# A change to a kernel

A Trainium2 kernel in Tile for eight cores. Each change is traced through the code before it is run; then its result is given, and at the end why.

## The inputs

From the reference program:

~~~python
D_MODEL = 1024
BATCH = 1
SEQ = 1024
DEPTH = 1
N_MIXERS = 2
N_HYENA_LAYERS = (DEPTH + N_MIXERS - 1) // N_MIXERS
N_NA_LAYERS = DEPTH // N_MIXERS
GRID_W = 64
RMS_EPS = 1e-6
HY_SHORT_CONV = 3
HY_EMB_DIM = 33
HY_N_BANDS = (HY_EMB_DIM - 1) // 2
HY_FILTER_WIDTH = 64
HY_FAST_DECAY_PCT = 0.3
HY_SLOW_DECAY_PCT = 1.5
HY_DECAY_TARGET = 1e-2
NA_HEADS = 16
NA_HEAD_DIM = D_MODEL // NA_HEADS
NA_KH = 8
NA_KW = 16
FFN_HIDDEN = -(-8 * D_MODEL // (3 * 256)) * 256
kernel_name = "hybrid_hyena_natten_encoder"
_drawn_inputs = setup_float32
def setup_float32(seed: int = 0) -> dict:
    key = jax.random.key(0)
    ks = iter(jax.random.split(key, 40))
    nrm = lambda shape, scale: scale * jax.random.normal(next(ks), shape, jnp.float32)
    D, F, NH, NN = D_MODEL, FFN_HIDDEN, N_HYENA_LAYERS, N_NA_LAYERS
    base_decay = jnp.abs(jnp.linspace(math.log(HY_DECAY_TARGET) / HY_SLOW_DECAY_PCT,
                                      math.log(HY_DECAY_TARGET) / HY_FAST_DECAY_PCT, D, dtype=jnp.float32))
    return {
        "x": nrm((BATCH, SEQ, D), 1.0),
        "norm_mix": 1.0 + nrm((DEPTH, D), 0.02),
        "norm_ffn": 1.0 + nrm((DEPTH, D), 0.02),
        "norm_final": 1.0 + nrm((D,), 0.02),
        "hy_w_in": nrm((NH, D, 3 * D), D ** -0.5),
        "hy_b_in": nrm((NH, 3 * D), 0.02),
        "hy_conv_w": nrm((NH, HY_SHORT_CONV, 3 * D), HY_SHORT_CONV ** -0.5),
        "hy_conv_b": nrm((NH, 3 * D), 0.02),
        "hy_f_w1": nrm((NH, HY_EMB_DIM, HY_FILTER_WIDTH), HY_EMB_DIM ** -0.5),
        "hy_f_b1": nrm((NH, HY_FILTER_WIDTH), 0.02),
        "hy_f_w2": nrm((NH, HY_FILTER_WIDTH, HY_FILTER_WIDTH), HY_FILTER_WIDTH ** -0.5),
        "hy_f_b2": nrm((NH, HY_FILTER_WIDTH), 0.02),
        "hy_f_w3": nrm((NH, HY_FILTER_WIDTH, HY_FILTER_WIDTH), HY_FILTER_WIDTH ** -0.5),
        "hy_f_b3": nrm((NH, HY_FILTER_WIDTH), 0.02),
        "hy_f_freq": 1.0 + nrm((NH, HY_FILTER_WIDTH), 0.02),
        "hy_f_wout": nrm((NH, HY_FILTER_WIDTH, 2 * D), HY_FILTER_WIDTH ** -0.5),
        "hy_decay": base_decay * (1.0 + nrm((NH, 2, D), 0.05)),
        "hy_skip": nrm((NH, D), 0.5),
        "hy_w_out": nrm((NH, D, D), D ** -0.5),
        "hy_b_out": nrm((NH, D), 0.02),
        "na_w_qkv": nrm((NN, D, 3 * D), D ** -0.5),
        "na_b_qkv": nrm((NN, 3 * D), 0.02),
        "na_rpb": nrm((NN, NA_HEADS, 2 * NA_KH - 1, 2 * NA_KW - 1), 0.02),
        "na_w_o": nrm((NN, D, D), D ** -0.5),
        "na_b_o": nrm((NN, D), 0.02),
        "ffn_w_gate": nrm((DEPTH, D, F), D ** -0.5),
        "ffn_w_up": nrm((DEPTH, D, F), D ** -0.5),
        "ffn_w_down": nrm((DEPTH, F, D), F ** -0.5),
    }
def setup_float32(seed=0):
    import zlib
    import numpy as np
    out = dict(_drawn_inputs(seed))
    spreads = {}
    factors = {'norm_mix': 3.148,
     'norm_ffn': 12.898,
     'norm_final': 8.961,
     'hy_b_in': 3.52,
     'hy_conv_b': 3.364,
     'hy_f_b1': 8.0,
     'hy_f_b2': 8.0,
     'hy_f_b3': 8.0,
     'hy_f_freq': 8.0,
     'hy_decay': 3.354,
     'hy_b_out': 22.552}
    for name, (base, spread) in spreads.items():
        noise = np.random.default_rng([zlib.crc32(name.encode()), seed]).standard_normal(out[name].shape)
        drawn = base * np.exp(spread * noise) if base else spread * noise
        out[name] = __import__('jax').numpy.asarray(drawn.astype(out[name].dtype))
    for name, factor in factors.items():
        out[name] = (out[name] * factor).astype(out[name].dtype)
    return out
def setup_inputs():
    return {k: jnp.asarray(v).astype(jnp.bfloat16) for k, v in setup_float32(0).items()}
~~~

## The kernel

This version passes the check below.

~~~python
import numpy as np
import ml_dtypes
from concourse import mybir
import concourse.bass as bass
from concourse.replica_groups import get_cc_xor_peer_info
BF = mybir.dt.bfloat16
F32 = mybir.dt.float32
ACT = mybir.ActivationFunctionType
ALU = mybir.AluOpType
EPS = 1e-6
ALL = [list(range(8))]
TWO_PI = 6.283185
MAGIC = 12582912.0
C8 = ("core_a", "core_b", "hbm")
NF = 4
SETS = ((0, 64), (64, 128))
def input_shard_spec():
    return {
        "hy_decay": (None, None, C8),
        "hy_skip": (None, C8),
        "ffn_w_gate": (None, None, "hbm"),
        "ffn_w_up": (None, None, "hbm"),
        "ffn_w_down": (None, "hbm", None),
    }
def _consts():
    bf = ml_dtypes.bfloat16
    n = np.arange(512)[:, None].astype(np.float64)
    j = np.arange(512)[None, :].astype(np.float64)
    th = np.pi * (2 * n + 1) * (4 * j + 1) / 4096.0
    mp = np.cos(th) + np.sin(th)
    mm = np.cos(th) - np.sin(th)
    perm = np.concatenate([np.arange(0, 512, 2), np.arange(1, 512, 2)])
    th1 = np.pi * (perm[:, None] + 1.0) * (4 * j + 1) / 2048.0
    cc, ss = np.cos(th1), np.sin(th1)
    def chunk(m):
        return m.reshape(4, 128, 512).transpose(1, 0, 2)
    fwd = np.stack([chunk(mp), chunk(mm)], axis=1)
    filt = np.stack([chunk(cc), chunk(ss)], axis=1)
    inv = np.stack([chunk(mp.T), chunk(mm.T)], axis=1)
    pos = np.concatenate([perm + 1, 1023 - perm])
    pos[1023] = 0
    L = 1024
    t = np.linspace(0.0, 1.0, L, dtype=np.float32).astype(np.float64)
    w = 2.0 * np.pi * np.arange(L) / L
    bands = np.linspace(1e-4, 15, 16)
    feat = np.concatenate([t[:, None], np.cos(bands[None] * w[:, None]), -np.sin(bands[None] * w[:, None])], axis=1)
    feat = feat[pos].T
    c0 = np.zeros((128, 592), np.float32)
    c0[0:33, 0:512] = feat[:, 0:512]
    c0[64:97, 0:512] = feat[:, 512:1024]
    c16 = c0[:, 512:528]
    c16[:, 0:8] = -t[pos].reshape(8, 128).T
    p = np.arange(128)
    c16[:, 8] = np.where(p % 2 == 0, 1.0, -1.0)
    c16[:, 9] = -c16[:, 8]
    c16[:, 10] = -0.5
    c0[:, 528:592] = np.eye(128).astype(bf).view(np.float32)
    return dict(
        fwd=np.ascontiguousarray(fwd).astype(bf),
        filt=np.ascontiguousarray(filt).astype(bf),
        inv=np.ascontiguousarray(inv).astype(bf),
        c0=c0,
    )
def kernel(tc, ins, outs):
    nc = tc.nc
    K = _consts()
    dr = {k: nc.inline_tensor(v, name="cst_" + k) for k, v in K.items()}
    out = outs[0]
    class Ordered:
        def __init__(self, eng):
            self.eng = eng
        def __getattr__(self, name):
            f = getattr(self.eng, name)
            return lambda *a, **k: tc.keep_in_program_order(f(*a, **k))
    vec, act, pool, pe = Ordered(nc.vector), Ordered(nc.scalar), Ordered(nc.gpsimd), Ordered(nc.tensor)
    sb = tc.alloc_tile_pool(name="sb", bufs=1)
    tmp = tc.alloc_tile_pool(name="tmp", bufs=2)
    psA = tc.alloc_tile_pool(name="psA", bufs=4, space=bass.MemoryType.PSUM)
    psB = tc.alloc_tile_pool(name="psB", bufs=4, space=bass.MemoryType.PSUM)
    turn = [0]
    def bank(name, shape=(128, 512), dt=F32, pool=None):
        if pool is None:
            turn[0] += 1
            pool = (psA, psB)[turn[0] % 2]
        return pool.tile(list(shape), dt, tag="b", name=name)
    def bankB(name, shape=(128, 512), dt=F32):
        return bank(name, shape, dt, psB)
    share = {
        "y1": "hh", "x1T": "hh", "xr": "ha", "h2X": "E", "aT": "win", "prr": "sq0", "prs": "sq1", "PQ": "muk", "GR": "hm01",
        "x2T": "hm01", "of": "muk", "x2g": "R1", "sq3": "R2", "x1g": "v", "sqT": "sq2", "sq3t": "s", "sq4": "v", "sq5": "x0g", "sq6": "R1", "sq7": "R2",
        "wd0": "filt", "wd1": "fwd", "oall0": "xT0", "oall1": "xT1",
    }
    def T(shape, dt, name):
        return sb.tile(list(shape), dt, name=name, tag=share.get(name, name))
    def after(inst, *deps):
        for d in deps:
            tc.add_manual_dep(inst.ins, d.ins.name, mybir.DependencyInfo(mybir.DependencyClass.Sync, mybir.DependencyReason.DATA), reason="hold")
    def load(out_, in_, *deps):
        d = nc.sync.dma_start(out=out_, in_=in_)
        tc.keep_in_program_order(d)
        after(d, *deps)
        return d
    mm, tr = pe.matmul, pe.transpose
    act.preload_act_table(ACT.Exp)
    dec = T([128, 2, 128], BF, "dec")
    act.dma_start(out=dec[:], in_=ins["hy_decay"][0:1].broadcast_to([128, 2, 128]))
    c16 = T([128, 16], F32, "c16")
    act.dma_start(out=c16[:], in_=dr["c0"][:, 512:528])
    c0 = T([128, 592], F32, "c0")
    act.dma_start(out=c0[:], in_=dr["c0"][:, :])
    w1d = T([112, 64], BF, "w1d")
    vec.memset(w1d[:], 0.0)
    for h in range(2):
        act.dma_start(out=w1d[64 * h:64 * h + 33, :], in_=ins["hy_f_w1"][0])
    rowsM = T([4, 128], BF, "rowsM")
    rowsG = T([8, 128], BF, "rowsG")
    load(rowsG[:], ins["norm_mix"].rearrange("o (c p) -> (o c) p", p=128))
    load(rowsM[3:4, :].rearrange("p (h c) -> p h c", h=2), ins["hy_f_b3"][0:1, :].unsqueeze(1).broadcast_to([1, 2, 64]))
    pid = nc.sync.partition_id()
    ch = bass.ds(pid * 128, 128)
    win = T([128, 8, 3, 128], BF, "win")
    wv = ins["hy_w_in"][0].rearrange("(k p) (g c) -> p k g c", p=128, g=3)
    xT = [T([128, 4, 1024], BF, "xT%d" % i) for i in range(2)]
    xv = ins["x"][0]
    xc = lambda c: xT[c // 4][:, c % 4, :]
    def loadx(i):
        tc.keep_in_program_order(nc.sync.dma_start_transpose(out=xT[i // 2][:, 2 * (i % 2):2 * (i % 2) + 2, :], in_=xv[:, 256 * i:256 * i + 256]))
    load(win[:, :, 2, :], wv[:, :, 2, ch])
    loadx(0)
    loadx(1)
    load(win[:, :, 1, :], wv[:, :, 1, ch])
    loadx(2)
    loadx(3)
    load(win[:, :, 0, :], wv[:, :, 0, ch])
    feat = c0[0:112, 0:512]
    ident = c0[:, 528:592].bitcast(BF)
    sgE = c16[:, 8:9]
    sgO = c16[:, 9:10]
    neg_half = c16[:, 10:11]
    w2d = T([128, 64], BF, "w2d")
    w3d = T([128, 64], BF, "w3d")
    rowsB = T([16, 128], BF, "rowsB")
    rowsL = T([24, 128], BF, "rowsL")
    wout2 = T([128, 2, 128], BF, "wout2")
    warm = T([128, 512], BF, "warm")
    vec.memset(warm[:], 1.0)
    def busy(n):
        pb = bank("pb")
        for _ in range(n):
            mm(pb[:], lhsT=warm[:, 0:128], rhs=warm[:], start=True, stop=True)
    def rowm(i, k):
        pool.dma_start(out=rowsM[i:i + 1, :].rearrange("p (h c) -> p h c", h=2), in_=ins[k][0:1, :].unsqueeze(1).broadcast_to([1, 2, 64]))
    for i, k in enumerate(("hy_f_freq", "hy_f_b1", "hy_f_b2")):
        rowm(i, k)
    for wd_, k in ((w2d, "hy_f_w2"), (w3d, "hy_f_w3")):
        for h in range(2):
            pool.dma_start(out=wd_[64 * h:64 * h + 64, :], in_=ins[k][0])
    mask2 = T([128, 128], BF, "mask2")
    vec.memset(mask2[:], 0.0)
    vec.memset(mask2[0:64, 0:64], 1.0)
    vec.memset(mask2[64:128, 64:128], 1.0)
    ones = T([128, 1], BF, "ones")
    vec.memset(ones[:], 1.0)
    zero8 = T([128, 8], BF, "zero8")
    vec.memset(zero8[:], 0.0)
    busy(9)
    dabs = T([128, 256], F32, "dabs")
    dec2 = dec[:].rearrange("p a b -> p (a b)")
    vec.scalar_tensor_tensor(out=dabs[:], in0=dec2, scalar=-1.0, in1=dec2, op0=ALU.mult, op1=ALU.max)
    E = T([128, 8, 256], BF, "E")
    for c in range(8):
        act.activation(out=E[:, c], in_=dabs[:], func=ACT.Exp, scale=c16[:, c:c + 1])
    act.preload_act_table(ACT.Silu)
    sq = [T([128, 1024], BF, "sq3t" if c == 3 else "sq%d" % c) for c in range(8)]
    def square(c):
        if c in (6,):
            vec.tensor_tensor(out=sq[c][:], in0=xc(c), in1=xc(c), op=ALU.mult)
        elif c in (1,):
            pool.tensor_tensor(out=sq[c][:], in0=xc(c), in1=xc(c), op=ALU.mult)
        else:
            act.activation(out=sq[c][:], in_=xc(c), func=ACT.Square)
    filt = T([128, 2, 4, 512], BF, "filt")
    load(filt[:], dr["filt"][:, :, :, :])
    load(rowsL[0:8, :], ins["norm_ffn"].rearrange("o (c p) -> (o c) p", p=128))
    load(rowsL[8:16, :], ins["norm_final"].rearrange("(c p) -> c p", p=128))
    load(rowsL[16:24, :], ins["hy_b_out"].rearrange("o (c p) -> (o c) p", p=128))
    xO = T([128, 8, 128], BF, "xO")
    for i in range(2):
        load(xO[:, 4 * i:4 * i + 4, :], xT[i][:, :, ch])
    fwd = T([128, 2, 4, 512], BF, "fwd")
    load(fwd[:], dr["fwd"][:, :, :, :])
    inv = T([128, 2, 4, 512], BF, "inv")
    load(inv[:], dr["inv"][:, :, :, :])
    wo = T([128, 8, 1024], BF, "wo")
    wov = ins["hy_w_out"][0].rearrange("(k p) d -> p k d", p=128)
    for i in range(2):
        load(wo[:, 4 * i:4 * i + 4], wov[:, 4 * i:4 * i + 4])
    wgv = ins["ffn_w_gate"][0].rearrange("(k p) f -> p k f", p=128)
    wuv = ins["ffn_w_up"][0].rearrange("(k p) f -> p k f", p=128)
    wdv = ins["ffn_w_down"][0].rearrange("(k p) d -> p k d", p=128)
    gu = []
    def load_gu(q, *deps):
        f0, f1 = 256 * q, min(256 * q + 256, 1408)
        t = T([128, 2, 8, f1 - f0], BF, "gu%d" % q)
        load(t[:, 0], wgv[:, :, f0:f1], *deps)
        load(t[:, 1], wuv[:, :, f0:f1], *deps)
        gu.append(t)
    load_gu(0)
    load_gu(1)
    load_gu(2)
    prM = bankB("prM", (128, 4), BF)
    tr(prM[:], rowsM[:], ident[0:4, 0:4])
    colsM = T([128, 4], F32, "colsM")
    vec.tensor_copy(out=colsM[:], in_=prM[:])
    s1 = T([128, 1], F32, "s1")
    vec.tensor_scalar(out=s1[:], in0=colsM[:, 0:1], scalar1=1.0 / (2 * np.pi), scalar2=None, op0=ALU.mult)
    s2 = T([128, 3], F32, "s2")
    vec.tensor_scalar(out=s2[:], in0=colsM[:, 1:4], scalar1=s1[:], scalar2=None, op0=ALU.mult)
    wf = []
    def wfold(w, p):
        t = T([p, 2, 64], F32, "wf%d" % len(wf))
        vec.tensor_tensor(out=t[:], in0=w[:].unsqueeze(1).broadcast_to([p, 2, 64]), in1=mask2[0:p].rearrange("p (a b) -> p a b", a=2), op=ALU.mult)
        wf.append(t)
    muk = T([128, 2, 512], F32, "muk")
    hm01 = T([128, 2, 512], F32, "hm01")
    h3 = T([128, 512], BF, "h3")
    hin = lambda l, c: feat[:, c] if l == 0 else hm01[:, l - 1, c]
    pm = {}
    def mlp_mm(l):
        for i in range(2):
            c = slice(256 * i, 256 * i + 256)
            pm[i] = bankB("pm%d%d" % (l, i), (128, 256))
            mm(pm[i][:], lhsT=wf[l][:].rearrange("p a b -> p (a b)"), rhs=hin(l, c), start=True, stop=True)
    def mlp_act(l):
        for i in range(2):
            c = slice(256 * i, 256 * i + 256)
            u, k = muk[:, 0, c], muk[:, 1, c]
            vec.tensor_scalar(out=u, in0=pm[i][:], scalar1=s1[:], scalar2=s2[:, l:l + 1], op0=ALU.mult, op1=ALU.add)
            vec.tensor_scalar(out=k, in0=u, scalar1=MAGIC, scalar2=MAGIC, op0=ALU.add, op1=ALU.subtract)
            vec.tensor_tensor(out=u, in0=u, in1=k, op=ALU.subtract)
            act.activation(out=hm01[:, l, c] if l < 2 else h3[:, c], in_=u, func=ACT.Sin, scale=TWO_PI)
    pz = {}
    def inproj(g, c0_, c1_):
        for hf in range(2):
            if c0_ == 0:
                pz[g, hf] = bank("pz%d%d" % (g, hf), pool=psA if g else psB)
            for c in range(c0_, c1_):
                mm(pz[g, hf][:], lhsT=win[:, c, g, :], rhs=xc(c)[:, 512 * hf:512 * hf + 512], start=(c == 0), stop=(c == 7))
    g1c = T([128, 8], BF, "g1c")
    def gain(g, eng, a, b):
        eng.tensor_tensor(out=win[:, a:b, g, :], in0=win[:, a:b, g, :], in1=g1c[:, a:b].unsqueeze(2).broadcast_to([128, b - a, 128]), op=ALU.mult)
    ms1 = T([128, 2, 8], F32, "ms1")
    def stats(i):
        pst = bankB("pst%d" % i, (128, 8))
        mm(pst[:], lhsT=warm[:, 0:128], rhs=zero8[:], start=True, stop=False)
        for c in range(4 * i, 4 * i + 4):
            for b in range(8):
                mm(pst[:, b:b + 1], lhsT=sq[c][:, 128 * b:128 * b + 128], rhs=ones[:], start=False, stop=(c == 4 * i + 3 and b == 7))
        return pst
    def evict_z(g, z):
        for hf in range(2):
            vec.tensor_tensor(out=z[:, 1 + 512 * hf:513 + 512 * hf], in0=pz[g, hf][:], in1=rbc1[:, 512 * hf:512 * hf + 512], op=ALU.mult)
    def conv(g, z):
        pc = []
        for hf in range(2):
            p = bank("pc%d%d" % (g, hf))
            for k in range(3):
                mm(p[:], lhsT=dg[g, k][:], rhs=z[:, 512 * hf + k:512 * hf + k + 512], start=(k == 0), stop=(k == 2))
            pc.append(p)
        return pc
    prG = bankB("prG", (128, 8), BF)
    tr(prG[:], rowsG[:], ident[0:8, 0:8])
    busy(2)
    wfold(w1d, 112)
    vec.tensor_copy(out=g1c[:], in_=prG[:])
    mlp_mm(0)
    gain(2, vec, 0, 4)
    mlp_act(0)
    wfold(w2d, 128)
    chp = bass.ds(nc.gpsimd.partition_id() * 128, 128)
    pool.dma_start(out=rowsB[0:9, :], in_=ins["hy_conv_w"].rearrange("o k (g c) -> (o k g) c", g=3)[:, chp])
    pool.dma_start(out=rowsB[9:12, :], in_=ins["hy_b_in"].rearrange("o (g c) -> (o g) c", g=3)[:, chp])
    pool.dma_start(out=rowsB[12:15, :], in_=ins["hy_conv_b"].rearrange("o (g c) -> (o g) c", g=3)[:, chp])
    pool.dma_start(out=rowsB[15:16, :], in_=ins["hy_skip"][:, :])
    for h in range(2):
        pool.dma_start(out=wout2[64 * h:64 * h + 64], in_=ins["hy_f_wout"][0].rearrange("w (d c) -> w d c", d=2)[:, :, chp])
    gain(2, pool, 4, 8)
    square(1)
    gain(1, pool, 4, 8)
    inproj(2, 0, 2)
    inproj(2, 2, 4)
    mlp_mm(1)
    gain(1, vec, 0, 4)
    square(0)
    mlp_act(1)
    wfold(w3d, 128)
    inproj(1, 0, 4)
    square(2)
    square(3)
    prB = bankB("prB", (128, 16), BF)
    tr(prB[:], rowsB[:], ident[0:16, 0:16])
    colsB = T([128, 16], F32, "colsB")
    vec.tensor_copy(out=colsB[:], in_=prB[:])
    zt = [T([128, 1026], BF, "zt%d" % i) for i in range(3)]
    for g in range(3):
        vec.tensor_scalar(out=zt[g][:, 0:1026:1025], in0=colsB[:, 9 + g:10 + g].broadcast_to([128, 2]), scalar1=-1.0, scalar2=None, op0=ALU.mult)
    cbias = T([128, 3], F32, "cbias")
    vec.tensor_tensor(out=cbias[:], in0=colsB[:, 0:3], in1=colsB[:, 3:6], op=ALU.add)
    vec.tensor_tensor(out=cbias[:], in0=cbias[:], in1=colsB[:, 6:9], op=ALU.add)
    vec.tensor_tensor(out=cbias[:], in0=cbias[:], in1=colsB[:, 9:12], op=ALU.mult)
    vec.tensor_tensor(out=cbias[:], in0=cbias[:], in1=colsB[:, 12:15], op=ALU.add)
    dg = {}
    for g in (2, 1):
        for k in range(3):
            dg[g, k] = T([128, 128], BF, "dg%d%d" % (g, k))
            pool.tensor_scalar(out=dg[g, k][:], in0=ident, scalar1=colsB[:, 3 * k + g:3 * k + g + 1], scalar2=None, op0=ALU.mult)
    gain(0, pool, 0, 8)
    inproj(2, 4, 6)
    inproj(1, 4, 6)
    square(4)
    mlp_mm(2)
    mlp_act(2)
    square(5)
    inproj(2, 6, 8)
    inproj(1, 6, 8)
    pst = stats(0)
    square(6)
    vec.tensor_scalar(out=ms1[:, 0], in0=pst[:], scalar1=1.0 / 1024.0, scalar2=EPS, op0=ALU.mult, op1=ALU.add)
    square(7)
    v = T([128, 1024], BF, "v")
    s = T([128, 1024], BF, "s")
    x0g = T([128, 1024], BF, "x0g")
    pst = stats(1)
    vec.scalar_tensor_tensor(out=ms1[:, 1], in0=pst[:], scalar=1.0 / 1024.0, in1=ms1[:, 0], op0=ALU.mult, op1=ALU.add)
    rs1 = T([128, 8], F32, "rs1")
    pool.tensor_tensor(out=rs1[:], in0=ms1[:, 1], in1=neg_half.broadcast_to([128, 8]), op=ALU.pow)
    identN = T([128, 128], BF, "identN")
    pool.tensor_scalar(out=identN[:], in0=ident, scalar1=-1.0, scalar2=None, op0=ALU.mult)
    for k in range(3):
        dg[0, k] = T([128, 128], BF, "dg0%d" % k)
    p00 = bankB("p00", (128, 1))
    mm(p00[:], lhsT=wout2[64:128, 0, :], rhs=h3[64:128, 511:512], start=True, stop=True)
    h00 = T([128, 1], F32, "h00")
    vec.tensor_copy(out=h00[:], in_=p00[:])
    vec.memset(h3[64:128, 511:512], 0.0)
    hh = T([128, 8, 256], BF, "hh")
    for q in range(4):
        ph = bankB("ph%d" % q, (128, 2, 256))
        for i in range(2):
            c = 2 * q + i
            b0 = 64 * (c // 4)
            mm(ph[:, i, :], lhsT=h3[b0:b0 + 64, 128 * (c % 4):128 * (c % 4) + 128],
               rhs=wout2[b0:b0 + 64].rearrange("p a b -> p (a b)"), start=True, stop=True)
        vec.tensor_tensor(out=hh[:, 2 * q:2 * q + 2, :], in0=ph[:], in1=E[:, 2 * q:2 * q + 2, :], op=ALU.mult)
    rs1h = T([128, 8], BF, "rs1h")
    vec.tensor_copy(out=rs1h[:], in_=rs1[:])
    ha = T([128, 8, 256], BF, "ha")
    prL = bankB("prL", (128, 24), BF)
    tr(prL[:], rowsL[:], ident[0:24, 0:24])
    colsL = T([128, 24], F32, "colsL")
    vec.tensor_copy(out=colsL[:], in_=prL[:])
    g2c, gfc, boc = colsL[:, 0:8], colsL[:, 8:16], colsL[:, 16:24]
    inproj(0, 0, 4)
    rbc1 = T([128, 1024], F32, "rbc1")
    for hf in range(2):
        prb1 = bankB("prb1%d" % hf, (128, 4, 128))
        for b in range(4):
            mm(prb1[:, b, :], lhsT=rs1h[:, 4 * hf + b:4 * hf + b + 1].broadcast_to([128, 128]), rhs=ident, start=True, stop=True)
        act.copy(out=rbc1[:, 512 * hf:512 * hf + 512], in_=prb1[:].rearrange("p a b -> p (a b)"))
    inproj(0, 4, 8)
    act.activation(out=ha[:], in_=hh[:], func=ACT.Abs)
    h00a = T([128, 1], F32, "h00a")
    act.activation(out=h00a[:], in_=h00[:], func=ACT.Abs)
    evict_z(2, zt[2])
    evict_z(1, zt[1])
    RC = T([128, 4, 2, 128], BF, "RC")
    RS = T([128, 4, 2, 128], BF, "RS")
    h0 = hh[:, :, 0:128]
    h1 = hh[:, :, 128:256]
    vec.tensor_tensor(out=RC[:, :, 0, :], in0=h0[:, 0:4], in1=h1[:, 0:4], op=ALU.add)
    pool.tensor_tensor(out=RS[:, :, 1, :], in0=h0[:, 0:4], in1=h1[:, 0:4], op=ALU.subtract)
    pool.tensor_tensor(out=RS[:, :, 0, :], in0=h0[:, 4:8], in1=h1[:, 4:8], op=ALU.add)
    vec.tensor_tensor(out=RC[:, :, 1, :], in0=h0[:, 4:8], in1=h1[:, 4:8], op=ALU.subtract)
    pc = conv(2, zt[2])
    for hf in range(2):
        act.activation(out=v[:, 512 * hf:512 * hf + 512], in_=pc[hf][:], func=ACT.Identity, bias=cbias[:, 2:3])
    pc = conv(1, zt[1])
    vec.scalar_tensor_tensor(out=s[:, 0:512], in0=pc[0][:], scalar=cbias[:, 1:2], in1=v[:, 0:512], op0=ALU.add, op1=ALU.mult)
    vec.scalar_tensor_tensor(out=s[:, 1023:511:-1], in0=pc[1][:], scalar=cbias[:, 1:2], in1=v[:, 512:1024], op0=ALU.add, op1=ALU.mult)
    evict_z(0, zt[0])
    for k in range(3):
        pool.tensor_scalar(out=dg[0, k][:], in0=ident, scalar1=colsB[:, 3 * k:3 * k + 1], scalar2=None, op0=ALU.mult)
    yrecv = T([128, 8, 128], BF, "yrecv")
    h2X = T([128, 2, 8, 128], BF, "h2X")
    prr = T([128, 8, 128], BF, "prr")
    oall = [T([128, 4, 1024], BF, "oall%d" % i) for i in range(2)]
    for o in oall:
        pool.memset(o[:].rearrange("p a b -> p (a b)").bitcast(F32), 0.0)
    GR = T([128, 4, 2, 2, 128], BF, "GR")
    def spectrum(jc):
        js = slice(128 * jc, 128 * jc + 128)
        pg = bank("pg%d" % jc, (128, 2, 2, 128))
        for par in range(2):
            for c in (2 * par, 2 * par + 1):
                mm(pg[:, par], lhsT=filt[:, 0, c, js], rhs=RC[:, c], start=(c == 2 * par), stop=False)
            for c in (2 * par, 2 * par + 1):
                mm(pg[:, par], lhsT=filt[:, 1, c, js], rhs=RS[:, c], start=False, stop=(par == 0 and c == 1))
        mm(pg[:, 1, 0, :], lhsT=warm[:, 0:128], rhs=Dk[:], start=False, stop=True)
        od = tmp.tile([128, 2, 128], F32, tag="od", name="od")
        act.copy(out=od[:], in_=pg[:, 1])
        vec.tensor_tensor(out=GR[:, jc, :, 0, :], in0=pg[:, 0], in1=od[:], op=ALU.add)
        vec.tensor_tensor(out=GR[:, jc, 0, 1, :], in0=od[:, 0], in1=pg[:, 0, 0], op=ALU.subtract)
        vec.tensor_tensor(out=GR[:, jc, 1, 1, :], in0=pg[:, 0, 1], in1=od[:, 1], op=ALU.subtract)
    psum_s = bank("ps_s", (128, 1))
    for c in range(8):
        for d in range(2):
            mm(psum_s[:], lhsT=ha[:, c, 128 * d:128 * d + 128], rhs=ones[:], start=(c == 0 and d == 0), stop=(c == 7 and d == 1))
    ssum = T([128, 1], F32, "ssum")
    vec.tensor_tensor(out=ssum[:], in0=psum_s[:], in1=h00a[:], op=ALU.add)
    ginv = T([128, 1], F32, "ginv")
    vec.reciprocal(out=ginv[:], in_=ssum[:])
    vec.tensor_scalar(out=ginv[:], in0=ginv[:], scalar1=1.0 / 2048.0, scalar2=None, op0=ALU.mult)
    dcol = T([128, 1], F32, "dcol")
    vec.scalar_tensor_tensor(out=dcol[:], in0=colsB[:, 15:16], scalar=ssum[:], in1=h00[:], op0=ALU.mult, op1=ALU.add)
    Dk = T([128, 128], BF, "Dk")
    pool.tensor_scalar(out=Dk[:], in0=ident, scalar1=dcol[:], scalar2=None, op0=ALU.mult)
    spectrum(0)
    psP = bank("psP", (128, 4, 128))
    psM = bank("psM", (128, 4, 128))
    for p, idn in ((psP, ident), (psM, identN)):
        for c in range(4):
            mm(p[:, c, :], lhsT=s[:, 128 * c:128 * c + 128], rhs=ident, start=True, stop=False)
            mm(p[:, c, :], lhsT=s[:, 512 + 128 * c:640 + 128 * c], rhs=idn[:], start=False, stop=True)
    R1 = T([128, 4, 2, 128], BF, "R1")
    R2 = T([128, 4, 2, 128], BF, "R2")
    vec.tensor_copy(out=R1[:, :, 0, :], in_=psP[:])
    act.activation(out=R1[:, :, 1, :], in_=psM[:], func=ACT.Copy, scale=sgE)
    vec.tensor_copy(out=R2[:, :, 0, :], in_=psM[:])
    act.activation(out=R2[:, :, 1, :], in_=psP[:], func=ACT.Copy, scale=sgO)
    PQ = T([128, 4, 2, 256], BF, "PQ")
    def forward(jc):
        pp = bank("pp%d" % jc, (128, 2, 256))
        for q, R in enumerate((R1, R2)):
            for c in range(4):
                mm(pp[:, q, :], lhsT=fwd[:, q, c, 128 * jc:128 * jc + 128], rhs=R[:, c].rearrange("p a b -> p (a b)"), start=(c == 0), stop=(c == 3))
        act.copy(out=PQ[:, jc], in_=pp[:])
    U = T([128, 4, 3, 128], BF, "U")
    V = T([128, 4, 3, 128], BF, "V")
    def product(hj):
        js = slice(2 * hj, 2 * hj + 2)
        P, Q = PQ[:, js, 0, :], PQ[:, js, 1, :]
        Gr = GR[:, js, 0].rearrange("p j a b -> p j (a b)")
        Gn = GR[:, js, 1].rearrange("p j a b -> p j (a b)")
        t1 = tmp.tile([128, 2, 256], BF, tag="t1", name="t1")
        t2 = tmp.tile([128, 2, 256], BF, tag="t2", name="t2")
        vec.tensor_tensor(out=t1[:], in0=P, in1=Gr, op=ALU.mult)
        vec.tensor_tensor(out=t2[:], in0=Q, in1=Gn, op=ALU.mult)
        vec.tensor_tensor(out=U[:, js, 0:2, :], in0=t1[:].rearrange("p j (a b) -> p j a b", a=2), in1=t2[:].rearrange("p j (a b) -> p j a b", a=2), op=ALU.add)
        t3 = tmp.tile([128, 2, 256], BF, tag="t1", name="t3")
        t4 = tmp.tile([128, 2, 256], BF, tag="t2", name="t4")
        vec.tensor_tensor(out=t3[:], in0=Q, in1=Gr, op=ALU.mult)
        vec.tensor_tensor(out=t4[:], in0=P, in1=Gn, op=ALU.mult)
        vec.tensor_tensor(out=V[:, js, 0:2, :], in0=t3[:].rearrange("p j (a b) -> p j a b", a=2), in1=t4[:].rearrange("p j (a b) -> p j a b", a=2), op=ALU.subtract)
        vec.tensor_scalar(out=V[:, js, 2, :], in0=V[:, js, 1, :], scalar1=-1.0, scalar2=None, op0=ALU.mult)
        vec.tensor_scalar(out=U[:, js, 2, :], in0=U[:, js, 1, :], scalar1=-1.0, scalar2=None, op0=ALU.mult)
    for jc in range(1, 4):
        spectrum(jc)
    forward(0)
    forward(1)
    product(0)
    forward(2)
    forward(3)
    product(1)
    pc = conv(0, zt[0])
    act.activation(out=x0g[:, 0:512], in_=pc[0][:], func=ACT.Identity, bias=cbias[:, 0:1])
    act.activation(out=x0g[:, 1023:511:-1], in_=pc[1][:], func=ACT.Identity, bias=cbias[:, 0:1])
    ym = [bank("ym%d" % i, (128, 256)) for i in range(2)]
    yp = [bank("yp%d" % i, (128, 256)) for i in range(2)]
    def inverse(y, i, jc, A, ca, B, cb, sg):
        a, b = 256 * i, 256 * i + 256
        mm(y[:], lhsT=A[:, jc, 0, :], rhs=inv[:, ca, jc, a:b], start=(jc == 0), stop=False)
        mm(y[:, 0::2], lhsT=B[:, jc, 2 - sg, :], rhs=inv[:, cb, jc, a:b:2], start=False, stop=False)
        mm(y[:, 1::2], lhsT=B[:, jc, 1 + sg, :], rhs=inv[:, cb, jc, a + 1:b:2], start=False, stop=(jc == 3))
    def inv_m(i, jc):
        inverse(ym[i], i, jc, V, 1, U, 0, 1)
    def inv_p(i, jc):
        inverse(yp[i], i, jc, U, 0, V, 1, 0)
    em = T([128, 512], F32, "em")
    for jc in (0, 1):
        for i in range(2):
            inv_m(i, jc)
            inv_p(i, jc)
    for i in range(2):
        for jc in (2, 3):
            inv_m(i, jc)
        act.activation(out=em[:, 256 * i:256 * i + 256], in_=ym[i][:], func=ACT.Copy, scale=ginv[:])
        for jc in (2, 3):
            inv_p(i, jc)
    busy(11)
    ysend = T([128, 1024], BF, "ysend")
    yt = T([128, 1024], BF, "yt")
    for i in range(2):
        a, b = 256 * i, 256 * i + 256
        vec.scalar_tensor_tensor(out=yt[:, a:b], in0=yp[i][:], scalar=ginv[:], in1=em[:, a:b], op0=ALU.mult, op1=ALU.add)
        vec.scalar_tensor_tensor(out=yt[:, 512 + a:512 + b], in0=yp[i][:], scalar=ginv[:], in1=em[:, a:b], op0=ALU.mult, op1=ALU.subtract)
        vec.tensor_tensor(out=ysend[:, a:b], in0=yt[:, a:b], in1=x0g[:, a:b], op=ALU.mult)
        vec.tensor_tensor(out=ysend[:, 1023 - a:1023 - b:-1], in0=yt[:, 512 + a:512 + b], in1=x0g[:, 512 + a:512 + b], op=ALU.mult)
    with tc.collective(replica_groups=ALL, shared_outs=[yrecv[:], h2X[:], prr[:], oall[0][:], oall[1][:]], sems=8, alternate_barrier_sems=True) as cc:
        def pair_send(dst, src, sem):
            for arm in tc.SwitchCoreId([mybir.EngineType.Pool], n=128):
                i = get_cc_xor_peer_info(arm.logical, 1, node_id_4=arm.node_id_4)
                cc.remote_dma(dst, src, remote_sem=sem, pid=i.peer_pid, routing_id=i.peer_routing_id, dma_engine_mask=i.peer_dma_mask)
            cc.wait_inc(sem, 16, acquire=[dst])
        inc = cc.remote_dma_broadcast_einops(yrecv[:], ysend[:].rearrange("p (s f) -> p s f", s=8), remote_sem=cc.sems[0], rearrange="R p S f -> S p R f")
        cc.wait_inc(cc.sems[0], inc, acquire=[yrecv[:]])
        x1T = T([128, 8, 128], F32, "x1T")
        x1g = T([128, 8, 128], BF, "x1g")
        sqT = T([128, 8, 128], BF, "sqT")
        pms = bank("pms", (128, 1))
        for dc in range(8):
            pw = bank("pw%d" % dc, (128, 128))
            for r in range(8):
                mm(pw[:], lhsT=wo[:, r, 128 * dc:128 * dc + 128], rhs=yrecv[:, r, :], start=(r == 0), stop=(r == 7))
            vec.scalar_tensor_tensor(out=x1T[:, dc, :], in0=pw[:], scalar=boc[:, dc:dc + 1], in1=xO[:, dc, :], op0=ALU.add, op1=ALU.add)
            act.activation(out=x1g[:, dc, :], in_=x1T[:, dc, :], func=ACT.Copy, scale=g2c[:, dc:dc + 1])
            pool.tensor_tensor(out=sqT[:, dc, :], in0=x1T[:, dc, :], in1=x1T[:, dc, :], op=ALU.mult)
        aT = T([128, 11, 2, 128], BF, "aT")
        rbc = T([128, 128], F32, "rbc")
        def gate_up_mm(hc, rhs, n):
            w = gu[hc // 2]
            i = hc % 2
            pf = bank("pf", (128, 2, n))
            for m in range(2):
                for k in range(8):
                    mm(pf[:, m, :], lhsT=w[:, m, k, 128 * i:128 * i + 128], rhs=rhs(k), start=(k == 0), stop=(k == 7))
            return pf
        def gate_up_ev(pf, n, rb, dst):
            g_, u_ = pf[:, 0, :], pf[:, 1, :]
            if rb:
                gt = tmp.tile([128, 2, 128], F32, tag="gt", name="gt")
                vec.tensor_tensor(out=gt[:], in0=pf[:], in1=rbc[:].unsqueeze(1).broadcast_to([128, 2, 128]), op=ALU.mult)
                g_, u_ = gt[:, 0, :], gt[:, 1, :]
            sl = tmp.tile([128, 256], BF, tag="sl", name="sl")
            act.activation(out=sl[:, 0:n], in_=g_, func=ACT.Silu)
            vec.tensor_tensor(out=dst, in0=u_, in1=sl[:, 0:n], op=ALU.mult)
        own = lambda k: x1g[:, k, :]
        pf0 = gate_up_mm(0, own, 128)
        for dc in range(8):
            mm(pms[:], lhsT=sqT[:, dc, :], rhs=ones[:], start=(dc == 0), stop=(dc == 7))
        ms2 = T([128, 1], F32, "ms2")
        vec.tensor_scalar(out=ms2[:], in0=pms[:], scalar1=1.0 / 1024.0, scalar2=EPS, op0=ALU.mult, op1=ALU.add)
        rs2 = T([128, 1], F32, "rs2")
        pool.tensor_tensor(out=rs2[:], in0=ms2[:], in1=neg_half, op=ALU.pow)
        rs2h = T([128, 1], BF, "rs2h")
        vec.tensor_copy(out=rs2h[:], in_=rs2[:])
        pf1 = gate_up_mm(1, own, 128)
        prb = bank("prb", (128, 128))
        mm(prb[:], lhsT=rs2h[:].broadcast_to([128, 128]), rhs=ident, start=True, stop=True)
        act.copy(out=rbc[:], in_=prb[:])
        for i in range(2):
            h2i = vec.tensor_tensor(out=h2X[:, 0, 4 * i:4 * i + 4, :], in0=x1g[:, 4 * i:4 * i + 4, :], in1=rbc[:].unsqueeze(1).broadcast_to([128, 4, 128]), op=ALU.mult)
        pair_send(h2X[:, 1], h2X[:, 0], cc.sems[1])
        for q in range(3, 6):
            load_gu(q, h2i)
        wd = [T([128, n, 1024], BF, "wd%d" % i) for i, n in enumerate((4, 4, 3))]
        for i, n in enumerate((4, 4, 3)):
            load(wd[i][:], wdv[:, 4 * i:4 * i + n], h2i)
        gate_up_ev(pf0, 128, True, aT[:, 0, 0, :])
        gate_up_ev(pf1, 128, True, aT[:, 1, 0, :])
        for hc in range(2, NF):
            gate_up_ev(gate_up_mm(hc, own, 128), 128, True, aT[:, hc, 0, :])
        for hc in range(NF, 11):
            gate_up_ev(gate_up_mm(hc, lambda k: h2X[:, :, k, :], 256), 256, False, aT[:, hc].rearrange("p a b -> p (a b)"))
        for hc in range(NF):
            gate_up_ev(gate_up_mm(hc, lambda k: h2X[:, 1, k, :], 128), 128, False, aT[:, hc, 1, :])
        prs = T([128, 8, 128], BF, "prs")
        xr = T([128, 8, 128], F32, "xr")
        order = list(range(NF, 11)) + list(range(NF))
        def down(dst, dc, side, t0, t1):
            for n, hc in enumerate(order):
                mm(dst, lhsT=wd[hc // 4][:, hc % 4, 128 * dc:128 * dc + 128], rhs=aT[:, hc, side, t0:t1], start=(n == 0), stop=(n == 10))
        for i in range(2):
            cs = slice(4 * i, 4 * i + 4)
            pd = bank("pd%d" % i, (128, 4, 128))
            for d in range(4):
                down(pd[:, d, :], 4 * i + d, 1, 0, 128)
            act.copy(out=prs[:, cs], in_=pd[:])
            pair_send(prr[:, cs], prs[:, cs], cc.sems[2 + i])
        for i in range(2):
            cs = slice(4 * i, 4 * i + 4)
            vec.tensor_tensor(out=xr[:, cs], in0=x1T[:, cs], in1=prr[:, cs], op=ALU.add)
        x2T = T([128, 8, 128], F32, "x2T")
        x2g = T([128, 8, 128], BF, "x2g")
        sq3 = T([128, 8, 128], BF, "sq3")
        of = T([64, 2, 1024], BF, "of")
        ov = out[0].rearrange("(r t) d -> t r d", t=128)
        po = {}
        def rows_mm(t, i):
            t0, t1 = SETS[t]
            p = po[t, i] = bank("po%d%d" % (t, i), (128, 4, t1 - t0))
            for d in range(4):
                down(p[:, d, :], 4 * i + d, 0, t0, t1)
        def rows_ev(t, i):
            t0, t1 = SETS[t]
            cs = slice(4 * i, 4 * i + 4)
            vec.tensor_tensor(out=x2T[:, cs, t0:t1], in0=po[t, i][:], in1=xr[:, cs, t0:t1], op=ALU.add)
            act.activation(out=sq3[:, cs, t0:t1], in_=x2T[:, cs, t0:t1], func=ACT.Square, scale=1.0 / 32.0)
            vec.tensor_tensor(out=x2g[:, cs, t0:t1], in0=x2T[:, cs, t0:t1], in1=gfc[:, cs].unsqueeze(2).broadcast_to([128, 4, t1 - t0]), op=ALU.mult)
        def rows_out(t):
            t0, t1 = SETS[t]
            n = t1 - t0
            pm3 = bank("pm3%d" % t, (n, 1))
            for dc in range(8):
                mm(pm3[:], lhsT=sq3[:, dc, t0:t1], rhs=ones[:], start=(dc == 0), stop=(dc == 7))
            ms3 = T([n, 1], F32, "ms3%d" % t)
            vec.tensor_scalar(out=ms3[:], in0=pm3[:], scalar1=EPS, scalar2=None, op0=ALU.add)
            rs3 = T([n, 1], F32, "rs3%d" % t)
            pool.tensor_tensor(out=rs3[:], in0=ms3[:], in1=neg_half[0:n], op=ALU.pow)
            o = of[0:n, t, :]
            for i in range(2):
                pt3 = bank("pt3%d%d" % (t, i), (n, 4, 128), BF)
                for d in range(4):
                    tr(pt3[:, d, :], x2g[:, 4 * i + d, t0:t1], ident)
                src = pt3[:].rearrange("p a b -> p (a b)")
                if i == 0:
                    vec.tensor_scalar(out=o[:, 0:512], in0=src, scalar1=rs3[:], scalar2=None, op0=ALU.mult)
                else:
                    act.activation(out=o[:, 512:1024], in_=src, func=ACT.Copy, scale=rs3[:])
            for arm in tc.SwitchCoreId([mybir.EngineType.Pool], n=128):
                rank = arm.logical % 8
                if rank:
                    p = get_cc_xor_peer_info(arm.logical, rank, node_id_4=arm.node_id_4)
                    cc.remote_dma(oall[rank // 4][t0:t1, rank % 4, :], o, remote_sem=cc.sems[4 + 2 * t + rank // 4], pid=p.peer_pid, routing_id=p.peer_routing_id, dma_engine_mask=p.peer_dma_mask)
                else:
                    cc.wait_inc(cc.sems[4 + 2 * t], 48, acquire=[oall[0][t0:t1]])
                    cc.wait_inc(cc.sems[5 + 2 * t], 32, acquire=[oall[1][t0:t1]])
            load(ov[t0:t1, 0, :], o)
            load(ov[t0:t1, 1:4, :], oall[0][t0:t1, 1:4])
            load(ov[t0:t1, 4:8, :], oall[1][t0:t1])
        rows_mm(0, 0)
        rows_ev(0, 0)
        rows_mm(0, 1)
        rows_ev(0, 1)
        rows_mm(1, 0)
        rows_out(0)
        rows_ev(1, 0)
        rows_mm(1, 1)
        rows_ev(1, 1)
        rows_out(1)
    psB.release()
    psA.release()
    tmp.release()
    sb.release()
~~~

## The check

Each version is built for the chip and then run in the instruction-level simulator with its race detector on. The run must end, and the outputs must be finite and agree with the reference within bounds. A version can fail by a data race, a semaphore race, a deadlock, NaN or inf, wrong values, a read of memory that it has not written, or a refusal by the build. The simulator fills memory that was never written with NaN and refuses most reads of bytes that still belong to an earlier tile. Tile gives a tile its slot at its first write; tiles of one tag take their slots in the order in which the code first writes them, while other ready work may be reordered; a deadlock over slots is found when the kernel is built.

## Change 1, to the kernel above

~~~diff
--- before.py
+++ after.py
@@ -76,12 +76,13 @@
     sb = tc.alloc_tile_pool(name="sb", bufs=1)
     tmp = tc.alloc_tile_pool(name="tmp", bufs=2)
     psA = tc.alloc_tile_pool(name="psA", bufs=4, space=bass.MemoryType.PSUM)
-    psB = tc.alloc_tile_pool(name="psB", bufs=4, space=bass.MemoryType.PSUM)
+    psB = tc.alloc_tile_pool(name="psB", bufs=2, space=bass.MemoryType.PSUM)
+    psC = tc.alloc_tile_pool(name="psC", bufs=2, space=bass.MemoryType.PSUM)
     turn = [0]
     def bank(name, shape=(128, 512), dt=F32, pool=None):
         if pool is None:
             turn[0] += 1
-            pool = (psA, psB)[turn[0] % 2]
+            pool = (psA, psB, psA, psC)[turn[0] % 4]
         return pool.tile(list(shape), dt, tag="b", name=name)
     def bankB(name, shape=(128, 512), dt=F32):
         return bank(name, shape, dt, psB)
@@ -108,16 +109,13 @@
     act.dma_start(out=c16[:], in_=dr["c0"][:, 512:528])
     c0 = T([128, 592], F32, "c0")
     act.dma_start(out=c0[:], in_=dr["c0"][:, :])
-    w1d = T([112, 64], BF, "w1d")
+    w1d = T([128, 64], BF, "w1d")
     vec.memset(w1d[:], 0.0)
-    for h in range(2):
-        act.dma_start(out=w1d[64 * h:64 * h + 33, :], in_=ins["hy_f_w1"][0])
     rowsM = T([4, 128], BF, "rowsM")
     rowsG = T([8, 128], BF, "rowsG")
-    load(rowsG[:], ins["norm_mix"].rearrange("o (c p) -> (o c) p", p=128))
-    load(rowsM[3:4, :].rearrange("p (h c) -> p h c", h=2), ins["hy_f_b3"][0:1, :].unsqueeze(1).broadcast_to([1, 2, 64]))
     pid = nc.sync.partition_id()
     ch = bass.ds(pid * 128, 128)
+    load(rowsG[:], ins["norm_mix"].rearrange("o (c p) -> (o c) p", p=128))
     win = T([128, 8, 3, 128], BF, "win")
     wv = ins["hy_w_in"][0].rearrange("(k p) (g c) -> p k g c", p=128, g=3)
     xT = [T([128, 4, 1024], BF, "xT%d" % i) for i in range(2)]
@@ -125,8 +123,8 @@
     xc = lambda c: xT[c // 4][:, c % 4, :]
     def loadx(i):
         tc.keep_in_program_order(nc.sync.dma_start_transpose(out=xT[i // 2][:, 2 * (i % 2):2 * (i % 2) + 2, :], in_=xv[:, 256 * i:256 * i + 256]))
+    loadx(0)
     load(win[:, :, 2, :], wv[:, :, 2, ch])
-    loadx(0)
     loadx(1)
     load(win[:, :, 1, :], wv[:, :, 1, ch])
     loadx(2)
@@ -150,11 +148,13 @@
             mm(pb[:], lhsT=warm[:, 0:128], rhs=warm[:], start=True, stop=True)
     def rowm(i, k):
         pool.dma_start(out=rowsM[i:i + 1, :].rearrange("p (h c) -> p h c", h=2), in_=ins[k][0:1, :].unsqueeze(1).broadcast_to([1, 2, 64]))
-    for i, k in enumerate(("hy_f_freq", "hy_f_b1", "hy_f_b2")):
+    def stack(w, k, n):
+        pool.dma_start(out=w[:].rearrange("(h p) c -> h p c", h=2)[:, 0:n, :], in_=ins[k][0].unsqueeze(0).broadcast_to([2, n, 64]))
+    stack(w1d, "hy_f_w1", 33)
+    for i, k in enumerate(("hy_f_freq", "hy_f_b1", "hy_f_b2", "hy_f_b3")):
         rowm(i, k)
-    for wd_, k in ((w2d, "hy_f_w2"), (w3d, "hy_f_w3")):
-        for h in range(2):
-            pool.dma_start(out=wd_[64 * h:64 * h + 64, :], in_=ins[k][0])
+    stack(w2d, "hy_f_w2", 64)
+    stack(w3d, "hy_f_w3", 64)
     mask2 = T([128, 128], BF, "mask2")
     vec.memset(mask2[:], 0.0)
     vec.memset(mask2[0:64, 0:64], 1.0)
@@ -173,7 +173,7 @@
     act.preload_act_table(ACT.Silu)
     sq = [T([128, 1024], BF, "sq3t" if c == 3 else "sq%d" % c) for c in range(8)]
     def square(c):
-        if c in (6,):
+        if c in (5, 6):
             vec.tensor_tensor(out=sq[c][:], in0=xc(c), in1=xc(c), op=ALU.mult)
         elif c in (1,):
             pool.tensor_tensor(out=sq[c][:], in0=xc(c), in1=xc(c), op=ALU.mult)
@@ -219,7 +219,7 @@
     wf = []
     def wfold(w, p):
         t = T([p, 2, 64], F32, "wf%d" % len(wf))
-        vec.tensor_tensor(out=t[:], in0=w[:].unsqueeze(1).broadcast_to([p, 2, 64]), in1=mask2[0:p].rearrange("p (a b) -> p a b", a=2), op=ALU.mult)
+        vec.tensor_tensor(out=t[:], in0=w[0:p].unsqueeze(1).broadcast_to([p, 2, 64]), in1=mask2[0:p].rearrange("p (a b) -> p a b", a=2), op=ALU.mult)
         wf.append(t)
     muk = T([128, 2, 512], F32, "muk")
     hm01 = T([128, 2, 512], F32, "hm01")
@@ -243,7 +243,7 @@
     def inproj(g, c0_, c1_):
         for hf in range(2):
             if c0_ == 0:
-                pz[g, hf] = bank("pz%d%d" % (g, hf), pool=psA if g else psB)
+                pz[g, hf] = bank("pz%d%d" % (g, hf), pool=psA if g else psC)
             for c in range(c0_, c1_):
                 mm(pz[g, hf][:], lhsT=win[:, c, g, :], rhs=xc(c)[:, 512 * hf:512 * hf + 512], start=(c == 0), stop=(c == 7))
     g1c = T([128, 8], BF, "g1c")
@@ -317,16 +317,16 @@
     gain(0, pool, 0, 8)
     inproj(2, 4, 6)
     inproj(1, 4, 6)
+    square(5)
+    square(6)
     square(4)
+    square(7)
     mlp_mm(2)
     mlp_act(2)
-    square(5)
     inproj(2, 6, 8)
     inproj(1, 6, 8)
     pst = stats(0)
-    square(6)
     vec.tensor_scalar(out=ms1[:, 0], in0=pst[:], scalar1=1.0 / 1024.0, scalar2=EPS, op0=ALU.mult, op1=ALU.add)
-    square(7)
     v = T([128, 1024], BF, "v")
     s = T([128, 1024], BF, "s")
     x0g = T([128, 1024], BF, "x0g")
@@ -344,7 +344,7 @@
     vec.tensor_copy(out=h00[:], in_=p00[:])
     vec.memset(h3[64:128, 511:512], 0.0)
     hh = T([128, 8, 256], BF, "hh")
-    for q in range(4):
+    def tap(q):
         ph = bankB("ph%d" % q, (128, 2, 256))
         for i in range(2):
             c = 2 * q + i
@@ -352,6 +352,12 @@
             mm(ph[:, i, :], lhsT=h3[b0:b0 + 64, 128 * (c % 4):128 * (c % 4) + 128],
                rhs=wout2[b0:b0 + 64].rearrange("p a b -> p (a b)"), start=True, stop=True)
         vec.tensor_tensor(out=hh[:, 2 * q:2 * q + 2, :], in0=ph[:], in1=E[:, 2 * q:2 * q + 2, :], op=ALU.mult)
+    tap(0)
+    inproj(0, 0, 2)
+    tap(1)
+    tap(2)
+    inproj(0, 2, 4)
+    tap(3)
     rs1h = T([128, 8], BF, "rs1h")
     vec.tensor_copy(out=rs1h[:], in_=rs1[:])
     ha = T([128, 8, 256], BF, "ha")
@@ -360,7 +366,6 @@
     colsL = T([128, 24], F32, "colsL")
     vec.tensor_copy(out=colsL[:], in_=prL[:])
     g2c, gfc, boc = colsL[:, 0:8], colsL[:, 8:16], colsL[:, 16:24]
-    inproj(0, 0, 4)
     rbc1 = T([128, 1024], F32, "rbc1")
     for hf in range(2):
         prb1 = bankB("prb1%d" % hf, (128, 4, 128))
@@ -384,10 +389,22 @@
     pc = conv(2, zt[2])
     for hf in range(2):
         act.activation(out=v[:, 512 * hf:512 * hf + 512], in_=pc[hf][:], func=ACT.Identity, bias=cbias[:, 2:3])
+    psum_s = bank("ps_s", (128, 1))
+    for c in range(8):
+        for d in range(2):
+            mm(psum_s[:], lhsT=ha[:, c, 128 * d:128 * d + 128], rhs=ones[:], start=(c == 0 and d == 0), stop=(c == 7 and d == 1))
+    ssum = T([128, 1], F32, "ssum")
+    vec.tensor_tensor(out=ssum[:], in0=psum_s[:], in1=h00a[:], op=ALU.add)
+    ginv = T([128, 1], F32, "ginv")
+    vec.reciprocal(out=ginv[:], in_=ssum[:])
+    vec.tensor_scalar(out=ginv[:], in0=ginv[:], scalar1=1.0 / 2048.0, scalar2=None, op0=ALU.mult)
+    dcol = T([128, 1], F32, "dcol")
+    vec.scalar_tensor_tensor(out=dcol[:], in0=colsB[:, 15:16], scalar=ssum[:], in1=h00[:], op0=ALU.mult, op1=ALU.add)
+    Dk = T([128, 128], BF, "Dk")
+    vec.tensor_scalar(out=Dk[:], in0=ident, scalar1=dcol[:], scalar2=None, op0=ALU.mult)
     pc = conv(1, zt[1])
     vec.scalar_tensor_tensor(out=s[:, 0:512], in0=pc[0][:], scalar=cbias[:, 1:2], in1=v[:, 0:512], op0=ALU.add, op1=ALU.mult)
     vec.scalar_tensor_tensor(out=s[:, 1023:511:-1], in0=pc[1][:], scalar=cbias[:, 1:2], in1=v[:, 512:1024], op0=ALU.add, op1=ALU.mult)
-    evict_z(0, zt[0])
     for k in range(3):
         pool.tensor_scalar(out=dg[0, k][:], in0=ident, scalar1=colsB[:, 3 * k:3 * k + 1], scalar2=None, op0=ALU.mult)
     yrecv = T([128, 8, 128], BF, "yrecv")
@@ -411,19 +428,6 @@
         vec.tensor_tensor(out=GR[:, jc, :, 0, :], in0=pg[:, 0], in1=od[:], op=ALU.add)
         vec.tensor_tensor(out=GR[:, jc, 0, 1, :], in0=od[:, 0], in1=pg[:, 0, 0], op=ALU.subtract)
         vec.tensor_tensor(out=GR[:, jc, 1, 1, :], in0=pg[:, 0, 1], in1=od[:, 1], op=ALU.subtract)
-    psum_s = bank("ps_s", (128, 1))
-    for c in range(8):
-        for d in range(2):
-            mm(psum_s[:], lhsT=ha[:, c, 128 * d:128 * d + 128], rhs=ones[:], start=(c == 0 and d == 0), stop=(c == 7 and d == 1))
-    ssum = T([128, 1], F32, "ssum")
-    vec.tensor_tensor(out=ssum[:], in0=psum_s[:], in1=h00a[:], op=ALU.add)
-    ginv = T([128, 1], F32, "ginv")
-    vec.reciprocal(out=ginv[:], in_=ssum[:])
-    vec.tensor_scalar(out=ginv[:], in0=ginv[:], scalar1=1.0 / 2048.0, scalar2=None, op0=ALU.mult)
-    dcol = T([128, 1], F32, "dcol")
-    vec.scalar_tensor_tensor(out=dcol[:], in0=colsB[:, 15:16], scalar=ssum[:], in1=h00[:], op0=ALU.mult, op1=ALU.add)
-    Dk = T([128, 128], BF, "Dk")
-    pool.tensor_scalar(out=Dk[:], in0=ident, scalar1=dcol[:], scalar2=None, op0=ALU.mult)
     spectrum(0)
     psP = bank("psP", (128, 4, 128))
     psM = bank("psM", (128, 4, 128))
@@ -437,6 +441,7 @@
     act.activation(out=R1[:, :, 1, :], in_=psM[:], func=ACT.Copy, scale=sgE)
     vec.tensor_copy(out=R2[:, :, 0, :], in_=psM[:])
     act.activation(out=R2[:, :, 1, :], in_=psP[:], func=ACT.Copy, scale=sgO)
+    evict_z(0, zt[0])
     PQ = T([128, 4, 2, 256], BF, "PQ")
     def forward(jc):
         pp = bank("pp%d" % jc, (128, 2, 256))
@@ -647,6 +652,7 @@
         rows_mm(1, 1)
         rows_ev(1, 1)
         rows_out(1)
+    psC.release()
     psB.release()
     psA.release()
     tmp.release()
~~~

### Trace

1. The diff in order, no judgement yet.
 - Pools: psB drops from 4 to 2 slots, new psC has 2. Rotation becomes `(psA, psB, psA, psC)[turn[0] % 4]`.
 - `w1d` grows to [128, 64]; its two Activation-queue loads go.
 - `rowsG` load moves below `pid`; the `rowsM[3:4]` load leaves the SP queue.
 - `loadx(0)` goes ahead of the `win` group 2 load.
 - `stack` loads w1d, w2d, w3d with one Pool DMA each; `rowm` also covers row 3.
 - `square(5)` goes to vector; squares 5, 6, 4, 7 come before `mlp_mm(2)`.
 - `wfold` reads `w[0:p]`.
 - `inproj(0, ...)` takes its banks from psC.
 - The `ph` loop becomes `tap(q)`, interleaved with `inproj(0, 0, 2)` and `inproj(0, 2, 4)`.
 - The `ps_s` to `Dk` block moves between conv(2) and conv(1); `Dk` is made on vector.
 - `evict_z(0, zt[0])` moves behind the R1 and R2 writes.
 - `psC.release()` is added.

2. PSUM space. Each slot is one bank: 4 + 2 + 2 = 8, the 8 banks of a partition in the Trainium skill's "PSUM — Partial Sum Buffer". The releases run psC, psB, psA, the reverse of allocation. Space fits.

3. `w1d` and `wfold`. The memset covers 128 rows; DMA rows 0..32 and 64..96 follow it on the same tile, so the write after the memset is tracked. `wfold(w1d, 112)` uses `w[0:112]`, giving [112, 2, 64] against `mask2[0:112]`. `feat` is `c0[0:112]`, so K matches at 112. The SBUF growth is nil per partition, since 64 bf16 columns remain.

4. `stack` destination: `w[:].rearrange("(h p) c -> h p c", h=2)[:, 0:n, :]`. Dim 0 steps 64 partitions with count 2, and dim 1 steps one partition with count 33 or 64. Is that a legal SBUF side? The Trainium skill's "DMA: Bandwidth & Descriptors" says such a pattern, with a non-leading dim stepping whole partitions, builds and runs but mis-addresses, except when walked through a DGE shape register. The printed lines do not show a shape register. This is a real risk to the values, met only once the kernel runs. It stays open and does not stop the build by that page.

5. `rowsM` row 3 is now written by `rowm(3, "hy_f_b3")` on Pool before `tr(prM[:], rowsM[:], ...)`. All four rows have a writer, and the enumeration order 0..3 matches columns 1:4 for the biases. Closed.

6. psB with two slots. Sequence on the tensor queue: pb, prM, prG, pm00, pm01, pm10, pm11, prB, pm20, pm21, pst0, pst1, p00, ph0..ph3, prL, prb10, prb11.
 - First: pm00 needs a slot of prM or prG; `colsM` and `g1c` copies precede anything on vector that needs pm00.
 - Middle: prB needs pm10 freed, done by `mlp_act(1)`, earlier on vector.
 - Then: ph0 needs pst1 freed by `ms1[:, 1]`, and ph2 needs ph0 freed by its own multiply.
 - Last: prb11 needs prL freed by the `colsL` copy.
 Of the matmuls, each releasing read depends only on earlier ones. No cycle in this stretch.

7. Squares. sq5 and sq6 on vector read xT1, loaded by `loadx(2)` and `loadx(3)`, which wait on nothing from vector. `stats(0)` reads sq0..3, `stats(1)` sq4..7, all written earlier in the code. Tags v, x0g, R1, R2 have v, x0g, R1 and R2 written only after `stats(1)`. Closed.

8. `inproj(0, ...)` coverage: 0..2, 2..4, 4..8 gives c = 0..7, start at 0, stop at 7. The two halves sit in banks of psC and the taps' `ph` tiles in banks of psB, so interleaved taps do not clear their bits.

9. Who holds psC? `inproj(0, 0, 2)` first writes pz00 and pz01, filling both psC slots. Their only reader is `evict_z(0, zt[0])`, through `in0=pz[g, hf][:]`. Both slots therefore stay taken until that call.

10. Which later tile asks psC? Only calls with `pool is None` advance `turn`. `busy(9)` gives turn 1 (psB) and `busy(2)` gives turn 2 (psA). All of pm, pst, ph, prL, prb1 and prB name psB, and pz names its own pool, so none advance it. Then:
 - pc20: turn 3, index 3, psC.
 - pc21: turn 4, psA.
 - ps_s: turn 5, psB.
 - pc10: turn 6, psA.
 - pc11: turn 7, psC.
 - pg0: turn 8, psA; psP: turn 9, psB; psM: turn 10, psA.

11. Can pc20 get a slot? It needs pz00 or pz01 released. In the new code `evict_z(0, ...)` follows `vec.tensor_copy(out=R1[:, :, 0, :], in_=psP[:])` and the R2 copy. Vector goes through `Ordered`, which applies `tc.keep_in_program_order`, so it cannot be hoisted over them. psP is made from `s`; `s` is `pc[0]` of conv(1) times `v`; `v` reads `pc[hf]` of conv(2), which is pc20. The tensor queue is Ordered too, so conv(1) and the psP matmuls sit behind pc20's first matmul.

12. The cycle: pc20's first write waits for the release of pz00 or pz01; that waits for `evict_z(0)`; that waits for psP; that waits for `v`; that waits for pc20. Does a miscount of `turn` rescue it? There are eight rotating allocations from pc20 to psM, and any four in a row include a psC one, so some tile is caught in the same way. In the earlier version `evict_z(0)` also stood after conv(2) and conv(1), but pc20 drew from a four-slot psB: pz00 and pz01 held two, leaving two for it. That slack is gone.

13. Remaining places. `Dk` on vector has bf16 `ident` and an fp32 [128, 1] scalar, both in SBUF: legal. `ha` and `h00a` are written before the moved ps_s sum; `Dk` precedes `spectrum(0)`. conv(0) reads zt[0] after the moved eviction. rbc1 is written before every eviction. No fault in these.

14. Weighing. The step 4 addressing risk would be met only at run time and is uncertain in its effect here. The psC cycle holds on every schedule, since both engines keep program order, and is found while slots are assigned. The forecast is a slot deadlock at build, at pc20 of conv(2).

Verdict before the run: it deadlocks (chance of passing: 3 in 100).

### Result

The version deadlocked.

~~~text
concourse.bass_interp.DeadlockException: Deadlock detected!
Tile pc20_507 (needed by I-508, InstMatmult from kernel.py::74) is waiting for a slot of tag 'b' of pool 'psC' (bufs=2); all of that tag's slots are held by pz00_444, pz01_447.
If the tiles on a line above must be live at the same time, raise bufs= for their tag or give some of them another tag.
Core 0, ins I-509, InstMatmult from kernel.py::74 deadlocked waiting for instruction I-508, InstMatmult from kernel.py::74 to start in instruction I-509
Core 0, ins I-510, InstMatmult from kernel.py::74 deadlocked waiting for instruction I-509, InstMatmult from kernel.py::74 to start in instruction I-510
Core 0, ins I-519, InstMatmult from kernel.py::74 deadlocked waiting for instruction I-518, InstMatmult from kernels/tile_own_67
~~~

## Trying a fix

Steps 9 to 12 found this fault: pc20_507, needed by I-508, waits on psC (bufs=2), held by pz00_444 and pz01_447. A repair must keep rotating tiles off psC until `evict_z(0, zt[0])` is traced; that preserves its later place, which moving it ahead of conv(2) would undo.

~~~diff
--- before.py
+++ after.py
@@ -80,8 +80,9 @@
     psC = tc.alloc_tile_pool(name="psC", bufs=2, space=bass.MemoryType.PSUM)
     turn = [0]
+    ring = [psA, psB]
     def bank(name, shape=(128, 512), dt=F32, pool=None):
         if pool is None:
             turn[0] += 1
-            pool = (psA, psB, psA, psC)[turn[0] % 4]
+            pool = ring[turn[0] % len(ring)]
         return pool.tile(list(shape), dt, tag="b", name=name)
     def bankB(name, shape=(128, 512), dt=F32):
@@ -443,4 +444,5 @@
     act.activation(out=R2[:, :, 1, :], in_=psP[:], func=ACT.Copy, scale=sgO)
     evict_z(0, zt[0])
+    ring[:] = [psA, psB, psA, psC]
     PQ = T([128, 4, 2, 256], BF, "PQ")
     def forward(jc):
~~~

Turns 3 to 10 now use psB and psA only. The two psB slots serve pc20, ps_s, pc11 and psP, each freed by a read placed before the next need; psA holds pc21, pc10, pg0 and psM after the evictions of groups 2 and 1. From turn 11, pg1, psC joins with its bank evicted. The eight-bank total stays. The remaining risk is the addressing of `stack` from step 4, which the deadlock may have hidden. Chance of passing: 85 in 100.

The patched version read memory that it had not written, or went out of bounds.

~~~text
concourse.bass_interp.WorkerFailure: Worker process crashed during simulation: 1 (exit code 1), 2 (exit code 1), 3 (exit code 1), 4 (exit code 1), 5 (exit code 1), 6 (exit code 1), 7 (exit code 1), 8 (exit code 1)
Worker 1 raised ValueError: w1d_116: access pattern [[4096, 2], [1, 2112]] at element offset 0, with 2-byte elements, spans bytes [0, 4224) of each partition, counted from the tensor's first byte there, but the tensor's bytes there are [0, 128). On trn2 a run past the end does not wrap into the next partition: it lands on whatever is allocated after the tensor in the same one. Keep the access inside the tensor, or allocate one tensor that covers the whole range
(The other workers' errors are in this exception's `raised`, and on stderr.)
~~~

### A second try, on top of the first

The slot deadlock is gone; it hid the addressing risk that step 4 left open. Worker 1 refuses w1d_116: pattern [[4096, 2], [1, 2112]] spans bytes [0, 4224) of each partition, while the tensor has [0, 128). In `stack`, dim 0 steps 64 partitions of 64 elements, which is 4096. Partition and column dims merge into 33 * 64 = 2112 elements, or 4224 bytes, read as a run inside one partition. The change's `out=w[:].rearrange("(h p) c -> h p c", h=2)[:, 0:n, :]` sets it off, and w2d and w3d repeat it with n = 64. Unless the destination is walked through a DGE shape register, a repair must step partitions in dim 0 alone. One DMA per half inside `stack` does so for all three callers and keeps the loads on Pool. The other workers' errors are not printed.

~~~diff
--- before.py
+++ after.py
@@ -151,5 +151,6 @@
         pool.dma_start(out=rowsM[i:i + 1, :].rearrange("p (h c) -> p h c", h=2), in_=ins[k][0:1, :].unsqueeze(1).broadcast_to([1, 2, 64]))
     def stack(w, k, n):
-        pool.dma_start(out=w[:].rearrange("(h p) c -> h p c", h=2)[:, 0:n, :], in_=ins[k][0].unsqueeze(0).broadcast_to([2, n, 64]))
+        for h in range(2):
+            pool.dma_start(out=w[64 * h:64 * h + n, :], in_=ins[k][0])
     stack(w1d, "hy_f_w1", 33)
     for i, k in enumerate(("hy_f_freq", "hy_f_b1", "hy_f_b2", "hy_f_b3")):
~~~

Each destination is now `w[64 * h:64 * h + n, :]`, n partitions of 64 columns, matching `ins[k][0]` at 33 or 64 rows. The memset still supplies w1d's zero rows, and `wfold` reads 0:112. The form is that of the kernel before the change. Three more Pool DMAs add no tile or bank. What remains is a fault in the later rotation or in the reordered stretch, which has not yet been simulated; slots at least passed the build. Chance of passing: 91 in 100.

The patched version passed the check.

The pass confirms that the two patches together let the version build and run; the patched version was not run on a chip. Both cure their faults. Given up are the single DMA per weight in `stack` and psC for turns 3 to 10. "A repair must keep rotating tiles off psC" is too strong: the eviction placed ahead of conv(2) also breaks the cycle, at the price of its later place, and with the eviction left late a psC slot that pz00 and pz01 do not hold would break it too.

## Why change 1 failed

A slot is freed only after every access to its tile; that is how Tile releases tiles, and the order on each queue comes from `keep_in_program_order`. Before the change pc20 drew on a pool of four slots with two free of pz tiles. The eviction already stood behind conv(2) and conv(1) on the vector queue, so the split of the banks closes the cycle even without the move.

The second fault has its own rule. On the SBUF side of a DMA the partitions come from dim 0 alone, and a later step runs on inside that partition's row; the Trainium skill's "SBUF — State Buffer" gives the rule for compute engines and points to its DMA form. Before the change one DMA per half kept to it, since each destination was a plain slice of rows.

On a chip. The build stops while the instructions are being ordered, so no program exists and nothing reaches a chip.

The trace in hindsight. The forecast was right: the version deadlocked at pc20. Steps 9 to 12 decided it, and step 10's count of turns 3 to 10 stands.

Step 4 left the `(h p) c -> h p c` destination open, and the first try's run settled it: once the slots were mended, the simulator refused that access as out of bounds. No shape register exempted it. Step 3's "DMA rows 0..32 and 64..96" is therefore what `stack` intended and not what its pattern addressed. Step 13's "No fault in these" concerns other places.

The patched version issues one DMA per half and lets psC join the rotation after `evict_z(0, zt[0])`.

To carry over. When a PSUM pool is split and tiles are handed out by a rotating counter, count the turn of each tile allocated while long-lived tiles fill a pool. Check that the reads that free those slots do not wait, through data or through the order of a queue, for a tile that needs one of the same slots while none is free. Treat an SBUF-side DMA pattern that steps partitions in a later dim as a fault of its own, unless it is a destination walked through a DGE shape register, since a build failure can hide it.
